# A change to a kernel

A Trainium2 kernel in Tile for eight cores. Each change is traced through the code before it is run; then its result is given, and at the end why.

## The inputs

From the reference program:

~~~python
D_MODEL = 1024
BATCH = 1
SEQ = 256
DEPTH = 2
HEAD_DIM = 64
D_MIX = D_MODEL
DN_HEADS = 6
DN_WIDTH = DN_HEADS * HEAD_DIM
FX_HEADS = 6
FX_WIDTH = FX_HEADS * HEAD_DIM
POOL_GROUPS = 4
POOL_WIDTH = D_MIX - DN_WIDTH - FX_WIDTH
POOL_GROUP_DIM = POOL_WIDTH // POOL_GROUPS
POOL_WINDOWS = (2, 4, 8, 16)
CONV_WIDTH = 4
DN_CHUNK = 64
FX_BLOCK = 128
D_FF = 2816
N_EXPERTS = 8
TOP_K = 2
D_FF_EXPERT = 1536
N_DENSE = (DEPTH + 1) // 2
N_MOE = DEPTH // 2
EPS = 1e-6
N_IN = 4 * DN_WIDTH + 2 * DN_HEADS + 3 * FX_WIDTH + FX_HEADS + POOL_WIDTH
kernel_name = 'hybrid_deltanet_fox_pool_moe'
F32 = jnp.float32
_drawn_inputs = setup_float32
def setup_float32(seed: int = 0) -> dict:
    key = jax.random.key(0)
    ks = list(jax.random.split(key, 32))
    counter = [0]
    def nk():
        counter[0] += 1
        return ks[counter[0] - 1]
    def nrm(shape, scale):
        return scale * jax.random.normal(nk(), shape, F32)
    def gain(shape):
        return 1.0 + nrm(shape, 0.05)
    L = DEPTH
    x = nrm((BATCH, SEQ, D_MODEL), 1.0)
    norm1 = gain((L, D_MODEL))
    w_in = nrm((L, D_MODEL, N_IN), D_MODEL ** -0.5)
    dn_conv = nrm((L, CONV_WIDTH, 3 * DN_WIDTH), CONV_WIDTH ** -0.5)
    dn_a_log = jnp.log(jax.random.uniform(nk(), (L, DN_HEADS), F32, 1.0, 16.0))
    dt0 = jnp.exp(jax.random.uniform(nk(), (L, DN_HEADS), F32, math.log(1e-3), math.log(1e-1)))
    dn_dt_bias = dt0 + jnp.log(-jnp.expm1(-dt0))
    dn_onorm = gain((L, HEAD_DIM))
    fx_qnorm = gain((L, HEAD_DIM))
    fx_knorm = gain((L, HEAD_DIM))
    fx_f_bias = 2.0 + nrm((L, FX_HEADS), 0.5)
    pool_w = nrm((L, POOL_GROUPS, POOL_GROUP_DIM, POOL_GROUP_DIM), POOL_GROUP_DIM ** -0.5)
    pool_scale = 1.0 + nrm((L, POOL_WIDTH), 0.1)
    w_out = nrm((L, D_MIX, D_MODEL), 0.5 * D_MIX ** -0.5)
    norm2 = gain((L, D_MODEL))
    ffn_gate = nrm((N_DENSE, D_MODEL, D_FF), D_MODEL ** -0.5)
    ffn_up = nrm((N_DENSE, D_MODEL, D_FF), D_MODEL ** -0.5)
    ffn_down = nrm((N_DENSE, D_FF, D_MODEL), 0.5 * D_FF ** -0.5)
    router = nrm((N_MOE, D_MODEL, N_EXPERTS), D_MODEL ** -0.5)
    moe_gate = nrm((N_MOE, N_EXPERTS, D_MODEL, D_FF_EXPERT), D_MODEL ** -0.5)
    moe_up = nrm((N_MOE, N_EXPERTS, D_MODEL, D_FF_EXPERT), D_MODEL ** -0.5)
    moe_down = nrm((N_MOE, N_EXPERTS, D_FF_EXPERT, D_MODEL), 0.5 * D_FF_EXPERT ** -0.5)
    return {'x': x, 'norm1': norm1, 'w_in': w_in, 'dn_conv': dn_conv, 'dn_a_log': dn_a_log,
            'dn_dt_bias': dn_dt_bias, 'dn_onorm': dn_onorm, 'fx_qnorm': fx_qnorm, 'fx_knorm': fx_knorm,
            'fx_f_bias': fx_f_bias, 'pool_w': pool_w, 'pool_scale': pool_scale, 'w_out': w_out,
            'norm2': norm2, 'ffn_gate': ffn_gate, 'ffn_up': ffn_up, 'ffn_down': ffn_down,
            'router': router, 'moe_gate': moe_gate, 'moe_up': moe_up, 'moe_down': moe_down}
def setup_float32(seed=0):
    import zlib
    import numpy as np
    out = dict(_drawn_inputs(seed))
    spreads = {}
    factors = {'fx_qnorm': 3.781, 'fx_knorm': 3.669}
    for name, (base, spread) in spreads.items():
        noise = np.random.default_rng([zlib.crc32(name.encode()), seed]).standard_normal(out[name].shape)
        drawn = base * np.exp(spread * noise) if base else spread * noise
        out[name] = __import__('jax').numpy.asarray(drawn.astype(out[name].dtype))
    for name, factor in factors.items():
        out[name] = (out[name] * factor).astype(out[name].dtype)
    return out
def setup_inputs():
    return {k: jnp.asarray(v).astype(jnp.bfloat16) for k, v in setup_float32(0).items()}
~~~

## The kernel

This version passes the check below. Parts that the changes do not touch are left out, as marked.

~~~python
import contextlib
import concourse.bass as bass
from concourse import mybir
F32 = mybir.dt.float32
BF = mybir.dt.bfloat16
I32 = mybir.dt.int32
AF = mybir.ActivationFunctionType
OP = mybir.AluOpType
AX = mybir.AxisListType
ET = mybir.EngineType
GROUPS = [list(range(8))]
AX8 = ("core_a", "core_b", "hbm")
EPS = 1e-6
NEG = -1.0e30
CLAMP = 40.0
LNEXP = "natural_log_exp_and_others"
def input_shard_spec():
    return {
        "w_out": (None, None, AX8),
        "ffn_gate": (None, None, AX8),
        "ffn_up": (None, None, AX8),
        "ffn_down": (None, AX8, None),
        "router": (None, AX8, None),
        "moe_gate": (None, AX8, None, None),
        "moe_up": (None, AX8, None, None),
        "moe_down": (None, AX8, None, None),
    }
def kernel(tc, ins, outs):
    nc = tc.nc
    with (
        tc.sbuf_pool(name="const", bufs=1) as cp,
        tc.sbuf_pool(name="work", bufs=1) as wp,
        tc.psum_pool(name="psum", bufs=2) as pp,
        nc.allow_low_precision("bf16 operands with fp32 accumulation"),
    ):
        with tc.manual_schedule(engines={ET.PE, ET.Activation, ET.DVE, ET.Pool}):
            _body(tc, nc, ins, outs[0], cp, wp, pp)
def _body(tc, nc, ins, out, cp, wp, pp):
    V, A, G, PE, SP = nc.vector, nc.scalar, nc.gpsimd, nc.tensor, nc.sync
    mm = PE.matmul
    def ct(shape, dt, name):
        return cp.tile(shape, dt, name=name)
    def wt(shape, dt, name, bufs=1):
        return wp.tile(shape, dt, name=name, tag=name, bufs=bufs)
    def ps(tag, shape, dt=F32):
        return pp.tile(shape, dt, name="ps_" + tag, tag=tag, bufs=1 if tag in ("c0", "c1") else 2)
    def rng(v, lo, hi):
        return nc.s_assert_within(v, lo, hi, skip_runtime_bounds_check_because="function of the core index in range(8)")
    def off(eng):
        pid = eng.partition_id()
        is6 = rng(eng.snap((pid * 43) >> 8), 0, 1)
        is7 = rng(eng.snap((pid + 1) >> 3), 0, 1)
        h = rng(eng.snap(pid - is6 - is7), 0, 5)
        return pid, is6, is7, h
    def spin(n, rhs=None, tag="pj"):
        w = 512 if rhs is None else 256
        p = ps(tag, [128, 512])
        for i in range(n):
            mm(p[:, 0:w], lhsT=warm[:, 0:128], rhs=warm[:] if rhs is None else rhs,
               start=True, stop=True)
# ... lines 61 to 64 left out
    A.dma_start(out=stg0[:], in_=ins["norm1"][0].rearrange("(k p) -> k p", p=128))
    A.preload_act_table_set(LNEXP)
    xtok = cp.tile([128, 2, 1024], BF, name="xtok", tag="ag", bufs=3)
    xsrc = ins["x"][0].rearrange("(b p) f -> p b f", p=128)
    for b in range(2):
        SP.dma_start(out=xtok[:, b, :], in_=xsrc[:, b, :])
    W3, W4 = [], []
    for l in range(2):
        W3.append(cp.tile([128, 8, 3, 128], BF, name=f"W3_{l}", tag=f"W3_{l}"))
# ... lines 74 to 76 left out
    def load_wab(l, e):
        e.dma_start(out=wab[:, l, :, 0:12], in_=wv[l][:, :, 1536:1548])
        e.dma_start(out=wab[:, l, :, 12:18], in_=wv[l][:, :, 2700:2706])
    load_wab(0, A)
    pb3 = ct([70, 3, 12], BF, "pb3")
    def load_pb3():
      for j, nm in enumerate(("dn_dt_bias", "dn_a_log", "fx_f_bias")):
        SP.dma_start(out=pb3[64:70, j, :], in_=ins[nm].rearrange("l h -> (l h)").unsqueeze(0).to_broadcast([6, 12]))
    pid, is6, is7, h = off(SP)
    def load_w3(l, b):
        if b == 0:
            o1 = h * 64 + is6 * (2706 - 320) + is7 * 128
            o2 = h * 64 + 1548 + is6 * (2770 - 1868) + is7 * 128
        else:
            o1 = h * 64 + 384 * b
            o2 = h * 64 + 1548 + 384 * b
        SP.dma_start(out=W3[l][:, :, b, 0:64], in_=wv[l][:, :, bass.ds(rng(SP.snap(o1), 0, 2898), 64)])
        SP.dma_start(out=W3[l][:, :, b, 64:128], in_=wv[l][:, :, bass.ds(rng(SP.snap(o2), 0, 2898), 64)])
    def load_w4(l):
        SP.dma_start(out=W4[l][:, :, 0:64], in_=wv[l][:, :, bass.ds(h * 64 + 1152, 64)])
# ... lines 97 to 101 left out
    SP.dma_start(out=stgA[0:8, :], in_=cv[:, 0, bass.ds(h * 64, 64)])
    SP.dma_start(out=stgA[8:16, :], in_=cv[:, 1, bass.ds(h * 64, 64)])
    SP.dma_start(out=stgA[16:24, :], in_=cv[:, 2, bass.ds(h * 64, 64)])
# ... lines 105 to 109 left out
    SP.dma_start(out=stag[0:2, 64:128], in_=ins["fx_qnorm"][:, :])
    SP.dma_start(out=stag[2:4, 64:128], in_=ins["fx_knorm"][:, :])
    SP.dma_start(out=stag[4:6, 0:64], in_=ins["dn_onorm"][:, :])
    SP.dma_start(out=stag[6:8, :], in_=ins["pool_scale"][:, bass.ds(is7 * 128, 128)])
    SP.dma_start(out=stag[8:10, :], in_=ins["norm1"][:, bass.ds(pid * 128, 128)])
    SP.dma_start(out=stag[10:12, :], in_=ins["norm2"][:, bass.ds(pid * 128, 128)])
    pw0 = ct([128, 2, 64], BF, "pw0")
    SP.dma_start(out=pw0[:], in_=ins["pool_w"][:, bass.ds(is7 * 2, 2)].rearrange("l g c d -> (g c) l d"))
    Wrb = ct([128, 8], BF, "Wrb")
    SP.dma_start(out=Wrb[:], in_=ins["router"][0])
    Wo = ct([128, 2, 8, 128], BF, "Wo")
    def load_wo(l):
        wo = ins["w_out"][l]
        SP.dma_start(out=Wo[0:64, l, 0:6, :], in_=wo[0:384, :].rearrange("(k p) c -> p k c", p=64))
        SP.dma_start(out=Wo[64:128, l, 0:6, :], in_=wo[384:768, :].rearrange("(k p) c -> p k c", p=64))
        SP.dma_start(out=Wo[:, l, 6:8, :], in_=wo[768:1024, :].rearrange("(k p) c -> p k c", p=128))
# ... lines 126 to 129 left out
    SP.dma_start(out=Wg[:], in_=ins["ffn_gate"][0].rearrange("(k p) c -> p k c", p=128))
    SP.dma_start(out=Wu[:], in_=ins["ffn_up"][0].rearrange("(k p) c -> p k c", p=128))
    SP.dma_start(out=Wd[:, 0:2, :], in_=ins["ffn_down"][0, 0:256, :].rearrange("(k p) c -> p k c", p=128))
    SP.dma_start(out=Wd[0:96, 2, :], in_=ins["ffn_down"][0, 256:352, :])
# ... lines 134 to 140 left out
    Md = ct([128, 12, 1024], BF, "Md")
# ... lines 142 to 144 left out
    def load_moe(k):
        SP.dma_start(out=Mg[:, k:k + 2, :], in_=mg[:, k:k + 2, :])
        SP.dma_start(out=Mu[:, k:k + 2, :], in_=mu[:, k:k + 2, :])
    SP.dma_start(out=Mg[:, 0:2, :], in_=mg[:, 0:2, :])
    def load_moe_mid():
        V.memset(Mg[0:1, 2:6:2, 0:1], 0.0)
        V.memset(Mu[0:1, 2:6:2, 0:1], 0.0)
        load_moe(2)
        load_moe(4)
    def load_moe_rest():
        V.memset(Mg[0:1, 6, 0:1], 0.0)
        V.memset(Mu[0:1, 0:8:6, 0:1], 0.0)
        V.memset(Md[0:1, 0:12:4, 0:1], 0.0)
        SP.dma_start(out=Mu[:, 0:2, :], in_=mu[:, 0:2, :])
        load_moe(6)
        for k in range(0, 12, 4):
            SP.dma_start(out=Md[:, k:k + 4, :], in_=md[:, k:k + 4, :])
# ... lines 162 to 168 left out
    R = slice(64, 70)
# ... lines 170 to 177 left out
    TLF = ct([128, 128], F32, "TLF")
# ... lines 179 to 206 left out
    ident = ct([128, 128], BF, "ident")
    V.tensor_scalar(ident[:], io_i[:], io_pf[:], None, OP.is_equal)
    identf = ct([128, 128], F32, "identf")
# ... lines 210 to 219 left out
    def ecol(i):
        return e6[R, i:i + 1]
    rc_ = ct([70, 16], F32, "rc_")
    def rcol(i):
        return rc_[R, i:i + 1]
# ... lines 225 to 244 left out
    def rsqrt(o, i, scale=1.0, post=-0.5):
        A.activation(o, i, AF.Ln, bias=epst[0:o.shape[0], :], scale=scale)
        A.activation(o, o, AF.Exp, scale=post)
    xT0 = cp.tile([128, 8, 256], BF, name="xT0", tag="ag", bufs=3)
    gT = ct([128, 8], F32, "gT")
    pg0 = ps("pj", [128, 8], BF)
    PE.transpose(pg0[:], stg0[:], ident[0:8, 0:8])
    V.tensor_copy(gT[:], pg0[:])
    junk = cp.tile([128, 8, 128], BF, name="junk", tag="agh", bufs=4)
# ... lines 254 to 257 left out
    for q, tag in enumerate(("c0", "c1", "fx", "pj")):
        px = ps(tag, [128, 2, 256], BF)
        for b in range(2):
            for k in range(2):
                PE.transpose(px[:, k, 128 * b:128 * b + 128],
                             xtok[:, b, (2 * q + k) * 128:(2 * q + k + 1) * 128], ident[:])
        for k in range(2):
            kk = 2 * q + k
            if kk not in (3, 5, 7):
                V.tensor_scalar(xT0[:, kk, :], px[:, k, :], gT[:, kk:kk + 1], None, OP.mult)
            else:
                A.activation(xT0[:, kk, :], px[:, k, :], AF.Copy, scale=gT[:, kk:kk + 1])
    def w4_cols(l):
        for j, (c0, s0) in enumerate(((hv, 0), (hv + 6, 1), (hv + 12, 2))):
            V.tensor_copy(W4[l][:, :, 64 + s0:70:3], wab[:, l, :, bass.ds(c0, 1)].to_broadcast([128, 8, 2]))
    spin(2)
    w4_cols(0)
    dg = wt([128, 2, 128], F32, "dg")
    for b in range(2):
        V.tensor_scalar(dg[:, b, :], identf[:], ss0[:, b:b + 1], 16.0 * 1024, OP.mult, OP.mult)
    pr0 = ps("fx", [128, 256])
    for b in range(2):
        mm(pr0[:, 128 * b:128 * b + 128], lhsT=onesr[:], rhs=dg[:, b, :], start=True, stop=True)
    r0 = wt([128, 256], F32, "r")
    A.copy(r0[:], pr0[:])
    def first_r():
        return r0
    win = ct([128, 1], F32, "win")
    ic16 = ct([128, 16], F32, "ic16")
# ... lines 287 to 289 left out
    V.tensor_scalar(rc_[R, 4:6], pt6[R, 0:2], rcol(0), None, OP.mult)
    V.scalar_tensor_tensor(rc_[R, 4:6], pt6[R, 4:6], rcol(10), rc_[R, 4:6], OP.mult, OP.add)
    V.tensor_scalar(win[:], sel[:, 1:2], 2.0, 2.0, OP.mult, OP.add)
    V.scalar_tensor_tensor(win[:], sel[:, 2:3], 4.0, win[:], OP.mult, OP.add)
    V.scalar_tensor_tensor(win[:], sel[:, 3:4], 8.0, win[:], OP.mult, OP.add)
    V.tensor_scalar(ic16[:], io_i[:, 0:16], 1.0, win[:], OP.add, OP.min)
    V.reciprocal(ic16[:], ic16[:])
    ea = ct([70, 2], F32, "ea")
    A.activation(ea[R, :], pt6[R, 2:4], AF.Exp)
    def rscales():
        for l in range(2):
            G.tensor_scalar(rcol(11 + l), ea[R, l:l + 1], ecol(0), -1.0, OP.mult, OP.mult)
            G.tensor_scalar(rcol(6 + l), ea[R, l:l + 1], ecol(3), -1.0, OP.mult, OP.mult)
            G.tensor_tensor(rcol(6 + l), rcol(6 + l), fb[R, :], OP.add)
    lmask = ct([128, 3, 128], BF, "lmask")
    for i, b in enumerate((2, 16)):
        vi = wt([128, 128], F32, "vi", 2)
        G.iota(vi[:], pattern=[[1, 128 // b], [0, b]], base=0, channel_multiplier=0,
               allow_small_or_imprecise_dtypes=True)
        G.tensor_scalar(lmask[:, 2 - 2 * i, :], vi[:], jf[:, i:i + 1], None, OP.is_equal)
    G.tensor_tensor(lmask[:, 1, :], lmask[:, 0, :], lmask[:, 2, :], OP.subtract)
    same16 = wt([128, 128], BF, "same16")
    G.tensor_copy(same16[:], lmask[:, 0, :])
    G.tensor_tensor(lmask[:, 0, :], ident[:], lmask[:, 2, :], OP.subtract)
    G.tensor_scalar(lmask[:, 2, :], same16[:], -1.0, 1.0, OP.mult, OP.add)
    cdiag = ct([64, 24, 64], BF, "cdiag")
    sA_ = ct([64, 24], F32, "sA_")
    def conv_cols():
        p = ps("c1", [64, 24], BF)
        PE.transpose(p[:], stgA[:], ident[0:24, 0:24])
        A.copy(sA_[:], p[:])
    def conv_diags(l):
        for b in (1, 0, 2):
            r = b * 8 + l * 4
            G.tensor_tensor(cdiag[:, r:r + 4, :], ident[0:64, 0:64].unsqueeze(1).to_broadcast([64, 4, 64]),
                            sA_[:, r:r + 4].unsqueeze(2).to_broadcast([64, 4, 64]), OP.mult)
    sT = ct([128, 12], F32, "sT")
    pls_ = ct([128, 2], F32, "pls_")
# ... lines 328 to 331 left out
    def pool_consts():
        G.tensor_copy(icnt[:], ic16[:, 15:16].to_broadcast([128, 256]))
        G.tensor_copy(icnt[:, 0:16], ic16[:])
    def late_params():
        p = ps("pj", [128, 12], BF)
        PE.transpose(p[:], stag[0:12, :], ident[0:12, 0:12])
        A.copy(sT[:], p[:])
        G.tensor_scalar(sT[:, 0:2], sT[:, 0:2], 0.125, None, OP.mult)
        G.tensor_scalar(onq[:], sT[0:64, 4:6], hsel[0:64, :], None, OP.mult)
        G.tensor_scalar(pls_[:], sT[:, 6:8], psel[:], None, OP.mult)
    def residual():
        pr = ps("c0", [128, 256])
        for b in range(2):
            mm(pr[:, b * 128:(b + 1) * 128], lhsT=xtok[:, b, bass.ds(pidp * 128, 128)], rhs=ident[:],
               start=True, stop=True)
        A.copy(res0[:], pr[:])
    io1 = ct([128, 128], F32, "io1")
    tri = ct([128, 128], BF, "tri")
    onesb = ct([128, 128], BF, "onesb")
    Wr = ct([128, 8], F32, "Wr")
    def moe_consts():
        G.tensor_scalar(io1[:], io_i[:], 1.0, None, OP.add)
        G.tensor_scalar(tri[:], io_i[:], io_pf[:], None, OP.is_ge)
        G.memset(onesb[:], 1.0)
        G.tensor_copy(Wr[:], Wrb[:])
    def exchange(sends, name):
        with multi([d for d, *_ in sends]) as send:
            for d, src, kind, pat in sends:
                send(d, src, kind, pat)
    @contextlib.contextmanager
    def multi(dsts):
        with tc.collective(replica_groups=GROUPS, shared_outs=[d[:] for d in dsts], sems=len(dsts)) as cc:
            sems, pend = list(cc.sems), []
            def send(d, src, kind, pat):
                sem = sems.pop(0)
                inc = cc.remote_dma_broadcast_einops(d[:], src, remote_sem=sem, **{kind: pat})
                pend.append((sem, inc, d))
            def wait():
                for sem, inc, d in pend:
                    cc.wait_inc(sem, inc, acquire=[d[:]])
                pend.clear()
            send.wait = wait
            yield send
            wait()
    def agtile(name):
        return cp.tile([128, 8, 256], BF, name=name, tag="ag", bufs=3)
    def allgather(src, name):
        dst = agtile(name)
        exchange([(dst, src, "repeat", "R p f -> S p R f")], name)
        return dst
    def share_x(res, gcol, name):
        xs = wt([128, 256], BF, "xs")
        V.tensor_scalar(xs[:], res[:], gcol, None, OP.mult)
        sq = wt([128, 256], BF, "sqs")
        A.activation(sq[:], res[:], AF.Square)
        p = ps("fx", [16, 256])
        mm(p[:], lhsT=ones16[:], rhs=sq[:], start=True, stop=True)
        ssr = wt([16, 256], BF, "ssr")
        V.tensor_copy(ssr[:], p[:])
        spin(3)
        spin(8, xs[:])
        dst = agtile(name)
        ssa = wt([128, 256], BF, "ssa")
        exchange([(dst, xs[:], "repeat", "R p f -> S p R f"),
                  (ssa, ssr[:], "repeat", "R p f -> S (R p) f")], name)
        return dst, ssa
    def row_rms(ssa):
        p = ps("fx", [128, 256])
        mm(p[:], lhsT=onesh[:], rhs=ssa[:], start=True, stop=True)
        r = wt([128, 256], F32, "r")
        rsqrt(r[:], p[:])
        return r
    D = slice(0, 64)
    H = slice(64, 128)
    JB = ((0, 256, 0), (256, 128, 128))
    def mixer(l, xT, rfun):
        pad = wt([128, 3, 260], BF, "pad")
        G.memset(pad[:, :, 0:4], 0.0)
        p4 = ps("pj", [70, 256])
        for k in range(8):
            if l and k == 4:
                r = rfun()
            mm(p4[:], lhsT=W4[l][:, k, :], rhs=xT[:, k, :], start=(k == 0), stop=(k == 7))
# ... lines 415 to 426 left out
        sz = wt([64, 256], F32, "sz")
        G.tensor_scalar(sz[:], t4[D, :], -CLAMP, None, OP.max)
        gz = wt([64, 256], F32, "gz")
        qk = wt([128, 2, 256], BF, "qk")
        vT = wt([128, 256], BF, "vT")
        val = wt([70, 256], F32, "val")
        XR, XL, XLb = (xrow[:, i, :] for i in range(3))
        pj = {}
        def proj(b, tag):
            pj[b] = ps(tag, [128, 256])
            for k in range(8):
                mm(pj[b][:], lhsT=W3[l][:, k, b, :], rhs=xT[:, k, :], start=(k == 0), stop=(k == 7))
        def scaled(b):
            V.tensor_tensor(pad[:, b, 4:260], pj[b][:], r[:], OP.mult)
        pc = {}
        sk = wt([64, 256], F32, "sk")
        sv = wt([64, 256], F32, "sv")
        sq = wt([64, 256], F32, "sq")
        def conv(b, tag):
            pc[b] = ps(tag, [64, 256])
            for tau in range(4):
                mm(pc[b][:], lhsT=cdiag[:, b * 8 + l * 4 + tau, :], rhs=pad[D, b, 1 + tau:257 + tau],
                   start=(tau == 0), stop=(tau == 3))
        def sig(t, i, src=None):
            A.activation(t, t if src is None else src, AF.Ln if i == 1 else AF.Exp, **(
                dict(bias=1.0) if i == 1 else dict(scale=-1.0)))
        def clamped(t, b):
            V.tensor_scalar(t, pc[b][:], -CLAMP, None, OP.max)
        sig(sz[:], 0)
        proj(1, "pj")
        scaled(1)
        G.tensor_copy(qk[H, 1, :], pad[H, 1, 4:260])
        V.tensor_scalar(rx[R, :], t4[R, :], rcol(2), rcol(4 + l), OP.mult, OP.add)
        proj(0, "c0")
        conv(1, "fx")
        scaled(0)
        G.tensor_copy(qk[H, 0, :], pad[H, 0, 4:260])
# ... lines 464 to 466 left out
        for i in range(3):
            sig(sk[:], i)
        V.scalar_tensor_tensor(rx[R, :], rx[R, :], 0.0, ra[R, :], OP.max, OP.add)
        V.tensor_tensor_scan(val[R, :], keep[R, :], rx[R, :], 0.0, OP.mult, OP.add)
        proj(2, "c1")
        conv(0, "sx")
        A.activation(XR[R, :], val[R, :], AF.Identity, scale=rcol(6 + l), bias=rcol(8))
        sig(sz[:], 1)
        V.tensor_scalar(XLb[R, :], val[R, :], rcol(11 + l), rcol(15), OP.mult, OP.add)
        sqk = wt([128, 2, 256], BF, "sqk")
        V.tensor_tensor(qk[D, 1, :], sk[:], pc[1][:], OP.mult)
        V.tensor_tensor(sqk[:, 1, :], qk[:, 1, :], qk[:, 1, :], OP.mult)
        scaled(2)
        V.tensor_scalar(XL[R, :], val[R, :], rcol(11 + l), rcol(9), OP.mult, OP.add)
        A.activation(sq[:], pc[0][:], AF.Relu, bias=clampt[D, :])
        if l == 0:
            late_params()
            pool_consts()
        Z = 16
# ... lines 486 to 490 left out
        G.memset(sA[:, 0:1], 0.0)
        G.tensor_tensor(sA[:, 1:], xp[:, 1:], xp[:, 0:Z + 255], OP.add)
        for w, c in ((2, 1), (4, 2), (8, 3)):
            G.tensor_tensor(tA[:, w:], sA[:, 0:Z + 256 - w], sel[:, c:c + 1].to_broadcast([128, Z + 256 - w]), OP.mult)
            G.tensor_tensor(sA[:, w:], sA[:, w:], tA[:, w:], OP.add)
            if w == 2:
                G.tensor_copy(vT[H], pad[H, 2, 4:260])
# ... lines 498 to 500 left out
        def expo_mat(x_, lhs, js=(0, 1)):
            for j in js:
                c0, n, i0 = JB[j]
                mm(x_[:, c0:c0 + n], lhsT=lhs[:, 128 * j:128 * j + 128], rhs=XR[:, i0:i0 + n], start=True, stop=False)
                mm(x_[:, c0:c0 + 128], lhsT=ident[:], rhs=mP[:], start=False, stop=True)
        EA = wt([128, 512], BF, "EA")
        EP = wt([128, 384], BF, "EP")
        rn = wt([128, 2, 256], F32, "rn")
        qn = wt([128, 2, 256], BF, "qn")
        spin(2 if l else 4, tag="c0")
        pn1 = ps("pj", [128, 256])
        mm(pn1[:], lhsT=bd[:], rhs=sqk[:, 1, :], start=True, stop=True)
        XA = ps("c0", [128, 512])
        expo_mat(XA, XLb)
        conv(2, "fx")
        rsqrt(rn[:, 1, :], pn1[:])
        A.activation(EA[:, 0:384], XA[:, 0:384], AF.Exp)
        V.scalar_tensor_tensor(qn[:, 1, :], qk[:, 1, :], sT[:, 2 + l:3 + l], rn[:, 1, :], OP.mult, OP.mult)
        XP = ps("fx", [128, 512])
        KK = ps("pj", [128, 512])
        for j, (c0, n, i0) in enumerate(JB):
            mm(KK[:, c0:c0 + n], lhsT=qn[D, 1, 128 * j:128 * j + 128], rhs=qn[D, 1, i0:i0 + n], start=True, stop=True)
        A.activation(sq[:], sq[:], AF.Exp, scale=-1.0, bias=clampt[D, :])
        sig(sq[:], 1)
# ... lines 525 to 527 left out
        def diag(t):
            return t.rearrange("p (a b) -> p a b", a=2)[:, :, 0:128]
        def lm(i):
            return lmask[:, i, :].unsqueeze(1).to_broadcast([128, 2, 128])
        Sl = wt([128, 3, 2, 128], BF, "Sl")
        EA0 = wt([128, 2, 128], BF, "EA0")
        V.tensor_tensor(EA0[:], diag(EA[:]), lm(0), OP.mult)
        V.tensor_tensor(Sl[:, 0], diag(KK[:]), EA0[:], OP.mult)
        S = wt([128, 2, 256], BF, "S")
        Sf = S[:].rearrange("p a b -> p (a b)")
        V.scalar_tensor_tensor(Sf[:, 0:384], KK[:, 0:384], -1.0, EA[:, 0:384], OP.mult, OP.mult)
        def masked(i):
            V.tensor_tensor(Sl[:, i], S[:, :, 0:128], lm(i), OP.mult)
# ... lines 541 to 544 left out
        PT = wt([128, 2, 256], BF, "PT")
# ... lines 546 to 552 left out
        FT = wt([128, 3, 128], BF, "FT")
# ... lines 554 to 558 left out
        def scores(qb, early):
            n = 128 * (qb + 1)
            if early:
                sc[qb] = ps("sx", [128, 256])
                mm(sc[qb][:, 0:n], lhsT=TLF[:], rhs=XR[:, 0:n], start=True, stop=False)
                mm(sc[qb][:, n - 128:n], lhsT=ident[:], rhs=mF[:], start=False, stop=False)
            else:
                mm(sc[qb][:, 0:n], lhsT=qn[H, 0, 128 * qb:128 * qb + 128], rhs=qn[H, 1, 0:n], start=False, stop=True)
        def rowmax(qb):
            n = 128 * (qb + 1)
            V.tensor_reduce(nmx[:, qb:qb + 1], sc[qb][:, 0:n], AX.X, OP.max, negate=True)
        def expo(qb):
            n = 128 * (qb + 1)
            A.activation(pe[:, qb, 0:n], sc[qb][:, 0:n], AF.Exp, bias=nmx[:, qb:qb + 1], accum_out=rs[:, qb:qb + 1])
        def norm(qb):
            V.reciprocal(rs[:, qb:qb + 1], rs[:, qb:qb + 1])
            V.tensor_scalar(rd[:, qb, :], ident[:], rs[:, qb:qb + 1], None, OP.mult)
        def after_0():
            V.tensor_tensor(qk[D, 0, :], sq[:], pc[0][:], OP.mult)
            V.tensor_tensor(sqk[:, 0, :], qk[:, 0, :], qk[:, 0, :], OP.mult)
            sig(sv[:], 1)
            sig(sz[:], 2)
            G.tensor_tensor(gz[:], sz[:], t4[D, :], OP.mult)
            expo_mat(XP, XL, (0,))
            pb = ps("pj", [128, 2])
            for j in range(2):
                mm(pb[:, j:j + 1], lhsT=XR[:, 128 * j:128 * j + 128], rhs=bcol[:], start=True, stop=True)
            st["pb"] = pb
        def after_a1():
            pn0 = ps("pj", [128, 256])
            mm(pn0[:], lhsT=bd[:], rhs=sqk[:, 0, :], start=True, stop=True)
            sig(sv[:], 2)
            A.activation(beta[:], st["pb"][:], AF.Exp)
            A.activation(rn[:, 0, :], pn0[:], AF.Ln, bias=epst[:])
            masked(2)
        def after_b1():
            V.tensor_tensor(vT[D], sv[:], pc[2][:], OP.mult)
            expo_mat(XP, XL, (1,))
            A.activation(rn[:, 0, :], rn[:, 0, :], AF.Exp, scale=-0.5)
            p = ps("pj", [128, 128], BF)
            PE.transpose(p[:], S[:, 0, 128:256], ident[:])
            V.tensor_copy(L10[:], p[:])
        def after_c1():
            V.scalar_tensor_tensor(qn[:, 0, :], qk[:, 0, :], sT[:, l:l + 1], rn[:, 0, :], OP.mult, OP.mult)
            A.activation(EP[:], XP[:, 0:384], AF.Exp)
            ptv = ps("pj", [128, 2, 128], BF)
            for j in range(2):
                PE.transpose(ptv[:, j, :], vT[:, 128 * j:128 * j + 128], ident[:])
            st["ptv"] = ptv
            scores(0, True)
        def after_d1():
            scores(1, False)
            for j in range(2):
                V.tensor_scalar(Rv[:, j, :], st["ptv"][:, j, 0:64], beta[:, j:j + 1], None, OP.mult)
            A.copy(Vf[:], st["ptv"][:, :, 64:128])
        def after_a2():
            scores(0, False)
            QK = ps("pj", [128, 512])
            for j, (c0, n, i0) in enumerate(JB):
                mm(QK[:, c0:c0 + n], lhsT=qn[D, 1, 128 * j:128 * j + 128], rhs=qn[D, 0, i0:i0 + n],
                   start=True, stop=True)
            rowmax(1)
            V.tensor_tensor(PT[:, 1, 0:128], QK[:, 256:384], EP[:, 256:384], OP.mult)
            st["QK"] = QK
        def after_b2():
            expo(1)
            rowmax(0)
            V.tensor_tensor(PT[:, 0, :], st["QK"][:, 0:256], EP[:, 0:256], OP.mult)
            st["py"] = ps("pj", [128, 256])
            mm(st["py"][:], lhsT=pw[:, l, :], rhs=yp[:], start=True, stop=True)
        def after_c2():
            expo(0)
            norm(1)
        def after_d2():
            A.activation(plm[:], st["py"][:], AF.Copy, scale=pls_[:, l:l + 1])
        def stage(n, build, name, bufs=1):
            out_ = []
            for d in range(2):
                p = ps(f"c{d}", [128, n, 128])
                build(p, d)
                t = wt([128, n, 128], BF, f"{name}{d}", bufs)
                (V.tensor_copy if d == 0 else A.copy)(t[:], p[:])
                out_.append(t)
            for _ in range(2):
                mm(XP[:, 384:512], lhsT=warm[:, 0:128], rhs=warm[:, 0:128], start=True, stop=True)
            return out_
        def acc(o, *terms):
            for i, (a_, b_) in enumerate(terms):
                mm(o, lhsT=a_, rhs=b_, start=(i == 0), stop=(i == len(terms) - 1))
        I_ = ident[:]
        masked(1)
        scores(1, True)
        def b0(p, d):
            acc(p[:, 1, :], (I_, I_), (Sl[:, 0, d, :], I_))
            acc(p[:, 0, :], (I_, I_), (I_, Sl[:, 0, d, :]))
        T = stage(2, b0, "xy", 2)
        after_0()
        for g, hooks in ((1, (after_a1, after_b1, after_c1, after_d1)), (2, (after_a2, after_b2, after_c2, after_d2))):
            def ba(p, d):
                acc(p[:, 0, :], (Sl[:, g, d, :], T[d][:, 1, :]))
                acc(p[:, 1, :], (T[d][:, 1, :], Sl[:, g, d, :]))
            E1 = stage(2, ba, "e")
            hooks[0]()
            def bb(p, d):
                e, et = E1[d][:, 0, :], E1[d][:, 1, :]
                acc(p[:, 0, :], (et, e))
                acc(p[:, 1, :], (e, et))
                acc(p[:, 2, :], (I_, T[d][:, 0, :]), (e, T[d][:, 0, :]))
            E2 = stage(3, bb, "f")
            hooks[1]()
            def bc(p, d):
                e, et, ft = (E2[d][:, i, :] for i in range(3))
                acc(p[:, 0, :], (et, e))
                acc(p[:, 1, :], (I_, ft), (e, ft))
            E4 = stage(2, bc, "g")
            hooks[2]()
            def bd_(p, d):
                e, gt = E4[d][:, 0, :], E4[d][:, 1, :]
                acc(p[:, 0, :], (I_, gt), (e, gt))
                if g == 1:
                    acc(p[:, 1, :], (gt, I_), (gt, e))
            T = stage(2 if g == 1 else 1, bd_, "xy" if g == 1 else "xz", 2 if g == 1 else 1)
            hooks[3]()
        def fox0():
            ppt = ps("fx", [128, 3, 128])
            for i, (qb, k0) in enumerate(((0, 0), (1, 0), (1, 128))):
                mm(ppt[:, i, :], lhsT=pe[:, qb, k0:k0 + 128], rhs=rd[:, qb, :], start=True, stop=True)
            V.tensor_copy(FT[:], ppt[:])
        def fox():
            pf = ps("fx", [128, 256])
            mm(pf[H, :], lhsT=Vf[:, 0, :], rhs=FT[:, 0:2, :].rearrange("p a b -> p (a b)"), start=True, stop=False)
            mm(pf[H, 128:256], lhsT=Vf[:, 1, :], rhs=FT[:, 2, :], start=False, stop=True)
            st["pf"] = pf
        U = wt([128, 2, 64], BF, "U")
        pu = ps("c0", [128, 64])
        mm(pu[:], lhsT=T[0][:, 0, :], rhs=Rv[:, 0, :], start=True, stop=True)
        V.tensor_copy(U[:, 0, :], pu[:])
        norm(0)
        pw_ = ps("c1", [128, 128])
        mm(pw_[:], lhsT=L10[:], rhs=T[1][:, 0, :], start=True, stop=True)
        WT = wt([128, 128], BF, "WT")
        A.copy(WT[:], pw_[:])
        pu = ps("c0", [128, 64])
        mm(pu[:], lhsT=T[1][:, 0, :], rhs=Rv[:, 1, :], start=True, stop=False)
        mm(pu[:], lhsT=WT[:], rhs=U[:, 0, :], start=False, stop=True)
        V.tensor_copy(U[:, 1, :], pu[:])
        fox0()
        pos_ = [ps("pj", [64, 128]) for _ in range(2)]
        mm(pos_[0][:], lhsT=U[:, 0, :], rhs=PT[:, 0, 0:128], start=True, stop=True)
        mm(pos_[1][:], lhsT=U[:, 0, :], rhs=PT[:, 0, 128:256], start=True, stop=False)
        osq = wt([64, 256], BF, "osq")
        og = wt([64, 256], F32, "sk")
        rno = wt([70, 256], F32, "ra")[0:64, :]
        pn2 = [ps(t, [64, 128]) for t in ("c0", "c1")]
        A.activation(osq[:, 0:128], pos_[0][:], AF.Square)
        mm(pos_[1][:], lhsT=U[:, 1, :], rhs=PT[:, 1, 0:128], start=False, stop=True)
        mm(pn2[0][:], lhsT=bd2[:], rhs=osq[:, 0:128], start=True, stop=True)
        A.activation(osq[:, 128:256], pos_[1][:], AF.Square)
        mm(pn2[1][:], lhsT=bd2[:], rhs=osq[:, 128:256], start=True, stop=True)
        fox()
        th = [slice(0, 128), slice(128, 256)]
        for b in range(2):
            A.activation(rno[:, th[b]], pn2[b][:], AF.Ln, bias=epst[0:64])
        for b in range(2):
            A.activation(rno[:, th[b]], rno[:, th[b]], AF.Exp, scale=nhsel[D, :])
        for b in range(2):
            V.scalar_tensor_tensor(og[:, th[b]], pos_[b][:], onq[:, l:l + 1], gz[:, th[b]], OP.mult, OP.mult)
            V.tensor_tensor(og[:, th[b]], og[:, th[b]], plm[D, th[b]], OP.add)
        V.scalar_tensor_tensor(snd[H], st["pf"][H], hsel[H], plm[H], OP.mult, OP.add)
        for b in range(2):
            V.tensor_tensor(snd[D, th[b]], og[:, th[b]], rno[:, th[b]], OP.mult)
        spin(6)
        spin(6, snd[:])
        return snd
    def wout(l, o, res, name):
        p = ps("c0", [128, 256])
        for k in range(8):
            mm(p[:], lhsT=Wo[:, l, k, :], rhs=o[:, k, :], start=(k == 0), stop=(k == 7))
        nres = ct([128, 256], F32, name)
        V.tensor_tensor(nres[:], p[:], res[:], OP.add)
        return nres
    snd = mixer(0, xT0, first_r)
    residual()
    o = allgather(snd[:], "o0")
    res1 = wout(0, o, res0, "res1")
    xT, ssa = share_x(res1, sT[:, 10:11], "xg1")
    moe_consts()
    hid = wt([128, 3, 256], BF, "hid")
    c0 = 0
    r = None
    for j, n in enumerate((128, 128, 96)):
        pg = ps("pj", [128, 256])
        pu = ps("sx", [128, 256])
        for k in range(8):
            mm(pg[0:n], lhsT=Wg[:, k, c0:c0 + n], rhs=xT[:, k, :], start=(k == 0), stop=(k == 7))
        if r is None:
            r = row_rms(ssa)
            A.preload_act_table_set("silu_and_others")
        for k in range(8):
            mm(pu[0:n], lhsT=Wu[:, k, c0:c0 + n], rhs=xT[:, k, :], start=(k == 0), stop=(k == 7))
        if j == 0:
            load_moe_mid()
        g = wt([128, 256], F32, "g", 2)
        V.tensor_tensor(g[0:n], pg[0:n], r[0:n], OP.mult)
        e = wt([128, 256], BF, "e", 2)
        A.activation(e[0:n], g[0:n], AF.Silu)
        u = wt([128, 256], BF, "u", 2)
        V.tensor_tensor(u[0:n], pu[0:n], r[0:n], OP.mult)
        V.tensor_tensor(hid[0:n, j, :], e[0:n], u[0:n], OP.mult)
        c0 += n
    A.preload_act_table_set(LNEXP)
    res2 = ct([128, 256], F32, "res2")
    parts = [cp.tile([128, 8, 128], BF, name=f"part{t}", tag="agh", bufs=4) for t in range(2)]
    rcs = [cp.tile([128, 8, 128], BF, name=f"rc0{t}", tag="agh", bufs=4) for t in range(2)]
    pds = {}
    def down(t, c0, js):
        if js[0] == 0:
            pds[t, c0] = ps({(0, 0): "c1", (0, 4): "fx", (1, 0): "pj", (1, 4): "sx"}[t, c0], [128, 4, 128])
        for j in js:
            n = (128, 128, 96)[j]
            for c in range(4):
                mm(pds[t, c0][:, c, :], lhsT=Wd[0:n, j, 128 * (c0 + c):128 * (c0 + c) + 128],
                   rhs=hid[0:n, j, 128 * t:128 * t + 128], start=(j == 0 and c == 0), stop=(j == 2 and c == 3))
    with multi(rcs) as send:
        down(0, 0, (0, 1))
        down(0, 4, (0, 1))
        down(1, 0, (0, 1))
        for t in range(2):
            down(t, 0, (2,))
            A.copy(parts[t][:, 0:4, :], pds[t, 0][:])
            down(t, 4, (0, 1, 2) if t else (2,))
            V.tensor_copy(parts[t][:, 4:6, :], pds[t, 4][:, 0:2, :])
            A.copy(parts[t][:, 6:8, :], pds[t, 4][:, 2:4, :])
            send(rcs[t], parts[t][:], "rearrange", "R p S f -> S p R f")
    w4_cols(1)
    conv_diags(1)
    spin(6)
    for t in range(2):
        p = ps(("c0", "c1")[t], [128, 128])
        for k in range(8):
            mm(p[:], lhsT=ident[:], rhs=rcs[t][:, k, :], start=(k == 0), stop=(k == 7))
        V.tensor_tensor(res2[:, 128 * t:128 * t + 128], p[:], res1[:, 128 * t:128 * t + 128], OP.add)
    xT, ssa = share_x(res2, sT[:, 9:10], "xg2")
    snd = mixer(1, xT, lambda: row_rms(ssa))
    o = allgather(snd[:], "o1")
    res3 = wout(1, o, res2, "res3")
    CAP = 96
    xgf = ct([128, 256], F32, "xgf")
    V.tensor_scalar(xgf[:], res3[:], sT[:, 11:12], None, OP.mult)
    xgb = wt([128, 256], BF, "xs")
    V.tensor_copy(xgb[:], xgf[:])
    sq3 = wt([128, 256], F32, "sq3")
    A.activation(sq3[:], res3[:], AF.Square)
    spin(5)
    pls = ps("pj", [128, 2, 9])
    for b in range(2):
        mm(pls[:, b, 0:8], lhsT=xgf[:, 128 * b:128 * b + 128], rhs=Wr[:], start=True, stop=True)
        mm(pls[:, b, 8:9], lhsT=sq3[:, 128 * b:128 * b + 128], rhs=onesr[:, 0:1], start=True, stop=True)
    lgs = wt([128, 2, 9], F32, "lgs")
    A.copy(lgs[:], pls[:])
    l6 = ct([128, 8, 18], F32, "l6")
    x6 = cp.tile([128, 8, 2, 128], BF, name="x6", tag="ag", bufs=3)
    with multi([l6, x6]) as send:
        send(l6, lgs[:].rearrange("p a b -> p (a b)"), "repeat", "R p f -> S p R f")
        ptx = ps("c1", [128, 2, 128], BF)
        for b in range(2):
            PE.transpose(ptx[:, b, :], xgb[:, 128 * b:128 * b + 128], ident[:])
        xs3 = wt([128, 2, 128], BF, "xs3")
        V.tensor_copy(xs3[:], ptx[:])
        send(x6, xs3[:], "repeat", "R p b f -> S p R b f")
        spin(5)
    lgt = ct([128, 2, 9], F32, "lgt")
    V.tensor_reduce(lgt[:].rearrange("p a b -> p (a b)"), l6[:].rearrange("p r f -> p f r"), AX.X, OP.add)
    rcl = ct([128, 2], F32, "rcl")
    A.activation(rcl[:].unsqueeze(2), lgt[:, :, 8:9], AF.Ln, bias=epst[:], scale=16.0)
    A.activation(rcl[:], rcl[:], AF.Exp, scale=-0.5)
    m8 = ct([128, 2, 8], F32, "m8")
    for b in range(2):
        V.max(m8[:, b, :], lgt[:, b, 0:8])
    mine = ct([128, 2, 1], F32, "mine")
    V.tensor_copy(mine[:], lgt[:, :, bass.ds(pidv, 1)])
    inm = ct([128, 2], F32, "inm")
    V.tensor_tensor(inm[:].unsqueeze(2), mine[:], m8[:, :, 1:2], OP.is_ge)
    inb = ct([128, 2], BF, "inb")
    V.tensor_copy(inb[:], inm[:])
    pcs = ps("fx", [128, 3])
    mm(pcs[:, 0:1], lhsT=tri[:], rhs=inb[:, 0:1], start=True, stop=True)
    mm(pcs[:, 1:2], lhsT=tri[:], rhs=inb[:, 1:2], start=True, stop=False)
    mm(pcs[:, 1:2], lhsT=onesb[:], rhs=inb[:, 0:1], start=False, stop=True)
    mm(pcs[:, 2:3], lhsT=onesb[:], rhs=inb[:, 0:1], start=True, stop=False)
    mm(pcs[:, 2:3], lhsT=onesb[:], rhs=inb[:, 1:2], start=False, stop=True)
    spin(3)
    pos = ct([128, 2], F32, "pos")
    V.tensor_copy(pos[:], pcs[:, 0:2])
    cnt = ct([1, 1], I32, "cnt")
    V.tensor_copy(cnt[:], pcs[0:1, 2:3])
    mr = ct([128, 2], F32, "mr")
    V.tensor_tensor(mr[:], inm[:], rcl[:], OP.mult)
    d3 = ct([128, 2, 2], F32, "d3")
    den = ct([128, 2, 1], F32, "den")
    gate = ct([128, 2], F32, "gate")
    late = cp.tile([128, 8, 3, 128], BF, name="late", tag="W3_0")
    latef = late[:].rearrange("p a b c -> p (a b c)")
    over = []
    resT = ct([128, 256], F32, "resT")
    def token_major():
        prt = ps("fx", [128, 2, 128])
        for b in range(2):
            mm(prt[:, b, :], lhsT=res3[:, 128 * b:128 * b + 128], rhs=identf[:], start=True, stop=True)
        A.copy(resT[:], prt[:].rearrange("p a b -> p (a b)"))
    def gates():
        V.tensor_tensor(d3[:, :, 0:1], mine[:], m8[:, :, 0:1], OP.subtract)
        V.tensor_tensor(d3[:, :, 1:2], m8[:, :, 1:2], m8[:, :, 0:1], OP.subtract)
        for b in range(2):
            A.activation(d3[:, b, :], d3[:, b, :], AF.Exp, scale=rcl[:, b:b + 1])
        V.tensor_scalar(den[:], d3[:, :, 1:2], 1.0, None, OP.add)
        V.reciprocal(den[:], den[:])
        V.tensor_tensor(gate[:].unsqueeze(2), d3[:, :, 0:1], den[:], OP.mult)
        V.tensor_tensor(gate[:], gate[:], inm[:], OP.mult)
    def expert(base):
        po_ = pos
        if base:
            po_ = wt([128, 2], F32, "posb")
            V.tensor_scalar(po_[:], pos[:], -float(base), None, OP.add)
        Pm = wt([128, 2, CAP], BF, "Pm")
        for b in range(2):
            V.tensor_scalar(Pm[:, b, :], io1[:, 0:CAP], po_[:, b:b + 1], mr[:, b:b + 1], OP.is_equal, OP.mult)
        xgs = wt([128, 8, CAP], BF, "xgs")
        for q in range(2):
            p = ps(("pj", "sx")[q], [128, 4, CAP])
            for k in range(4):
                for b in range(2):
                    mm(p[:, k, :], lhsT=x6[:, 4 * q + k, b, :], rhs=Pm[:, b, :], start=(b == 0), stop=(b == 1))
            (A.copy if q else V.tensor_copy)(xgs[:, 4 * q:4 * q + 4, :], p[:])
        if not base:
            gates()
        A.preload_act_table_set("silu_and_others")
        Pg = wt([128, 2, CAP], BF, "Pg")
        for b in range(2):
            V.tensor_scalar(Pg[:, b, :], io1[:, 0:CAP], po_[:, b:b + 1], gate[:, b:b + 1], OP.is_equal, OP.mult)
        PgT = wt([CAP, 2, 128], BF, "PgT")
        hm = latef[:, 0:12 * CAP].rearrange("p (a b) -> p a b", a=12)
        ym = latef[:, 1536:2560]
        for j in range(0, 12, 2):
            pg = ps("pj", [128, 2, CAP])
            pu = ps("sx", [128, 2, CAP])
            for w_, p in ((Mg, pg), (Mu, pu)):
                for i in range(2):
                    for k in range(8):
                        mm(p[:, i, :], lhsT=w_[:, k, 128 * (j + i):128 * (j + i) + 128], rhs=xgs[:, k, :],
                           start=(k == 0), stop=(k == 7))
            e = wt([128, 2, CAP], BF, "em", 2)
            A.activation(e[:], pg[:], AF.Silu)
            V.tensor_tensor(hm[:, j:j + 2, :], pu[:], e[:], OP.mult)
            if j == 4:
                ppg = ps("fx", [CAP, 2, 128], BF)
                for b in range(2):
                    PE.transpose(ppg[:, b, :], Pg[:, b, :], ident[:])
                V.tensor_copy(PgT[:], ppg[:])
                if not base:
                    token_major()
                    over.append(nc.values_load(cnt[0:1, 0:1], engines=[ET.PE, ET.Activation, ET.DVE, ET.Pool, ET.SP],
                                               min_val=0, max_val=256))
        for q in range(2):
            p = ps(("c1", "fx")[q], [CAP, 512])
            for j in range(12):
                mm(p[:], lhsT=hm[:, j, :], rhs=Md[:, j, 512 * q:512 * q + 512], start=(j == 0), stop=(j == 11))
            if q:
                A.copy(ym[0:CAP, 512:768], p[:, 0:256])
                V.tensor_copy(ym[0:CAP, 768:1024], p[:, 256:512])
            else:
                V.tensor_copy(ym[0:CAP, 0:512], p[:])
        for b in range(2):
            pq = []
            for q in range(2):
                p = ps(("pj", "sx")[q], [128, 4, 128])
                mm(p[:].rearrange("p a b -> p (a b)"), lhsT=PgT[:, b, :], rhs=ym[0:CAP, 512 * q:512 * q + 512],
                   start=True, stop=True)
                pq.append(p)
            yield pq
    pms = [cp.tile([128, 8, 128], BF, name=f"pm{b}", tag="agh", bufs=4) for b in range(2)]
    rcs = [cp.tile([128, 8, 128], BF, name=f"rc1{b}", tag="agh", bufs=4) for b in range(2)]
    fin = ct([128, 2, 128], BF, "fin")
    fo_t = cp.tile([128, 8, 3, 128], BF, name="fo_t", tag="W3_1")
    fo_f = fo_t[:].rearrange("p a b c -> p (a b c)")
    fos = [fo_f[:, 1024 * b:1024 * b + 1024].rearrange("p (k c) -> p k c", k=8) for b in range(2)]
    with multi(rcs + fos) as send:
        for b, pq in enumerate(expert(0)):
            V.tensor_copy(pms[b][:, 0:4, :], pq[0][:])
            A.copy(pms[b][:, 4:8, :], pq[1][:])
        with tc.If(over[0] > CAP):
            for base in (CAP, 2 * CAP):
                for b, pq in enumerate(expert(base)):
                    for q in range(2):
                        V.tensor_tensor(pms[b][:, 4 * q:4 * q + 4, :], pq[q][:], pms[b][:, 4 * q:4 * q + 4, :], OP.add)
        for b in range(2):
            send(rcs[b], pms[b][:], "rearrange", "R p S f -> S p R f")
        send.wait()
        for b in range(2):
            p = ps(("c1", "fx")[b], [128, 128])
            for k in range(8):
                mm(p[:], lhsT=ident[:], rhs=rcs[b][:, k, :], start=(k == 0), stop=(k == 7))
            V.tensor_tensor(fin[:, b, :], p[:], resT[:, 128 * b:128 * b + 128], OP.add)
            send(fos[b], fin[:, b, :], "repeat", "R p f -> S p R f")
    for b in range(2):
        SP.dma_start(out=out[0, 128 * b:128 * b + 128, :], in_=fos[b][:].rearrange("p k c -> p (k c)"))
~~~

## The check

Each version is built for the chip and then run in the instruction-level simulator with its race detector on. The run must end, and the outputs must be finite and agree with the reference within bounds. A version can fail by a data race, a semaphore race, a deadlock, NaN or inf, wrong values, a read of memory that it has not written, or a refusal by the build. The simulator fills memory that was never written with NaN and refuses most reads of bytes that still belong to an earlier tile. Tile gives a tile its slot at its first write; tiles of one tag take their slots in the order in which the code first writes them, while other ready work may be reordered; a deadlock over slots is found when the kernel is built. The race detector takes semaphore waits and drains, with what follows from them, as order. Queue order serves between TensorE's matmuls and transposes, except in the row-tile case below; on another engine it does not order a compute instruction's write after an earlier compute instruction's read, whatever the distance. It also counts as data races, when nothing orders them, two engines on one PSUM bank and 32-partition quadrant, reads included; two matmuls from different row tiles of one tiling mode into one bank and quadrant; and two Pool instructions in which different Q7 cores both read or both write the same 16 partitions, the cores being counted from each operand's start partition. A wait on an engine's compute instruction covers its earlier compute instructions. Most reads of SBUF or PSUM bytes last written under another tensor's name are refused, padding included.

## Change 1, to the kernel above

~~~diff
--- before.py
+++ after.py
@@ -739,6 +739,7 @@
         return nres
     snd = mixer(0, xT0, first_r)
     residual()
+    spin(4)
     o = allgather(snd[:], "o0")
     res1 = wout(0, o, res0, "res1")
     xT, ssa = share_x(res1, sT[:, 10:11], "xg1")
@@ -841,17 +842,15 @@
     V.tensor_tensor(inm[:].unsqueeze(2), mine[:], m8[:, :, 1:2], OP.is_ge)
     inb = ct([128, 2], BF, "inb")
     V.tensor_copy(inb[:], inm[:])
-    pcs = ps("fx", [128, 3])
+    pcs = ps("fx", [128, 2])
     mm(pcs[:, 0:1], lhsT=tri[:], rhs=inb[:, 0:1], start=True, stop=True)
     mm(pcs[:, 1:2], lhsT=tri[:], rhs=inb[:, 1:2], start=True, stop=False)
     mm(pcs[:, 1:2], lhsT=onesb[:], rhs=inb[:, 0:1], start=False, stop=True)
-    mm(pcs[:, 2:3], lhsT=onesb[:], rhs=inb[:, 0:1], start=True, stop=False)
-    mm(pcs[:, 2:3], lhsT=onesb[:], rhs=inb[:, 1:2], start=False, stop=True)
     spin(3)
     pos = ct([128, 2], F32, "pos")
     V.tensor_copy(pos[:], pcs[:, 0:2])
     cnt = ct([1, 1], I32, "cnt")
-    V.tensor_copy(cnt[:], pcs[0:1, 2:3])
+    in8 = ct([128, 2, 8], BF, "in8")
     mr = ct([128, 2], F32, "mr")
     V.tensor_tensor(mr[:], inm[:], rcl[:], OP.mult)
     d3 = ct([128, 2, 2], F32, "d3")
@@ -860,12 +859,14 @@
     late = cp.tile([128, 8, 3, 128], BF, name="late", tag="W3_0")
     latef = late[:].rearrange("p a b c -> p (a b c)")
     over = []
-    resT = ct([128, 256], F32, "resT")
-    def token_major():
-        prt = ps("fx", [128, 2, 128])
-        for b in range(2):
-            mm(prt[:, b, :], lhsT=res3[:, 128 * b:128 * b + 128], rhs=identf[:], start=True, stop=True)
-        A.copy(resT[:], prt[:].rearrange("p a b -> p (a b)"))
+    cntf = ct([1, 1], F32, "cntf")
+    def crowd():
+        V.tensor_tensor(in8[:], lgt[:, :, 0:8], m8[:, :, 1:2].to_broadcast([128, 2, 8]), OP.is_ge)
+        pc8 = ps("fx", [128, 8])
+        for b in range(2):
+            mm(pc8[:], lhsT=onesb[:], rhs=in8[:, b, :], start=(b == 0), stop=(b == 1))
+        V.tensor_reduce(cntf[:], pc8[0:1, :], AX.X, OP.max)
+        V.tensor_copy(cnt[:], cntf[:])
     def gates():
         V.tensor_tensor(d3[:, :, 0:1], mine[:], m8[:, :, 0:1], OP.subtract)
         V.tensor_tensor(d3[:, :, 1:2], m8[:, :, 1:2], m8[:, :, 0:1], OP.subtract)
@@ -875,7 +876,13 @@
         V.reciprocal(den[:], den[:])
         V.tensor_tensor(gate[:].unsqueeze(2), d3[:, :, 0:1], den[:], OP.mult)
         V.tensor_tensor(gate[:], gate[:], inm[:], OP.mult)
-    def expert(base):
+    pga = cp.tile([CAP, 8, 2, 128], BF, name="pga", tag="ag", bufs=3)
+    rcs = [cp.tile([CAP, 8, 64], BF, name=f"rc1{h}", tag="agh", bufs=4) for h in range(2)]
+    fin = ct([128, 2, 128], BF, "fin")
+    fo_t = cp.tile([128, 8, 3, 128], BF, name="fo_t", tag="W3_1")
+    fo_f = fo_t[:].rearrange("p a b c -> p (a b c)")
+    fos = [fo_f[:, 1024 * b:1024 * b + 1024].rearrange("p (k c) -> p k c", k=8) for b in range(2)]
+    def expert(base, send):
         po_ = pos
         if base:
             po_ = wt([128, 2], F32, "posb")
@@ -915,50 +922,51 @@
                 for b in range(2):
                     PE.transpose(ppg[:, b, :], Pg[:, b, :], ident[:])
                 V.tensor_copy(PgT[:], ppg[:])
+                send(pga, PgT[:], "repeat", "R p b f -> S p R b f")
                 if not base:
-                    token_major()
+                    crowd()
                     over.append(nc.values_load(cnt[0:1, 0:1], engines=[ET.PE, ET.Activation, ET.DVE, ET.Pool, ET.SP],
                                                min_val=0, max_val=256))
-        for q in range(2):
-            p = ps(("c1", "fx")[q], [CAP, 512])
+        yv = ym[0:CAP, :].rearrange("p (h s f) -> p h s f", h=2, s=8)
+        for h, s0, n, tag in ((0, 0, 8, "c1"), (1, 0, 4, "fx"), (1, 4, 4, "c0")):
+            p = ps(tag, [CAP, n, 64])
             for j in range(12):
-                mm(p[:], lhsT=hm[:, j, :], rhs=Md[:, j, 512 * q:512 * q + 512], start=(j == 0), stop=(j == 11))
-            if q:
-                A.copy(ym[0:CAP, 512:768], p[:, 0:256])
-                V.tensor_copy(ym[0:CAP, 768:1024], p[:, 256:512])
-            else:
-                V.tensor_copy(ym[0:CAP, 0:512], p[:])
-        for b in range(2):
-            pq = []
-            for q in range(2):
-                p = ps(("pj", "sx")[q], [128, 4, 128])
-                mm(p[:].rearrange("p a b -> p (a b)"), lhsT=PgT[:, b, :], rhs=ym[0:CAP, 512 * q:512 * q + 512],
-                   start=True, stop=True)
-                pq.append(p)
-            yield pq
-    pms = [cp.tile([128, 8, 128], BF, name=f"pm{b}", tag="agh", bufs=4) for b in range(2)]
-    rcs = [cp.tile([128, 8, 128], BF, name=f"rc1{b}", tag="agh", bufs=4) for b in range(2)]
-    fin = ct([128, 2, 128], BF, "fin")
-    fo_t = cp.tile([128, 8, 3, 128], BF, name="fo_t", tag="W3_1")
-    fo_f = fo_t[:].rearrange("p a b c -> p (a b c)")
-    fos = [fo_f[:, 1024 * b:1024 * b + 1024].rearrange("p (k c) -> p k c", k=8) for b in range(2)]
-    with multi(rcs + fos) as send:
-        for b, pq in enumerate(expert(0)):
-            V.tensor_copy(pms[b][:, 0:4, :], pq[0][:])
-            A.copy(pms[b][:, 4:8, :], pq[1][:])
-        with tc.If(over[0] > CAP):
-            for base in (CAP, 2 * CAP):
-                for b, pq in enumerate(expert(base)):
-                    for q in range(2):
-                        V.tensor_tensor(pms[b][:, 4 * q:4 * q + 4, :], pq[q][:], pms[b][:, 4 * q:4 * q + 4, :], OP.add)
-        for b in range(2):
-            send(rcs[b], pms[b][:], "rearrange", "R p S f -> S p R f")
+                mm(p[:], lhsT=hm[:, j, :],
+                   rhs=Md[:, j, :].rearrange("p (s h f) -> p h s f", s=8, h=2)[:, h, s0:s0 + n, :],
+                   start=(j == 0), stop=(j == 11))
+            (A.copy if h else V.tensor_copy)(yv[:, h, s0:s0 + n, :], p[:])
+            if s0 + n == 8:
+                send(rcs[h], yv[:, h], "rearrange", "R p S f -> S p R f")
         send.wait()
-        for b in range(2):
-            p = ps(("c1", "fx")[b], [128, 128])
-            for k in range(8):
-                mm(p[:], lhsT=ident[:], rhs=rcs[b][:, k, :], start=(k == 0), stop=(k == 7))
-            V.tensor_tensor(fin[:, b, :], p[:], resT[:, 128 * b:128 * b + 128], OP.add)
+        po = {(b, h): ps(("pj", "sx")[b], [128, 64]) for b in range(2) for h in range(2)}
+        for b, h in po:
+            if not base:
+                mm(po[b, h][:], lhsT=res3[:, 128 * b:128 * b + 128], rhs=identf[:, 64 * h:64 * h + 64],
+                   start=True, stop=False)
+        for h in range(2):
+            for b in range(2):
+                for e_ in range(8):
+                    mm(po[b, h][:], lhsT=pga[:, e_, b, :], rhs=rcs[h][:, e_, :],
+                       start=(base > 0 and e_ == 0), stop=(e_ == 7))
+        return po
+    def store():
+        for b in range(2):
+            SP.dma_start(out=out[0, 128 * b:128 * b + 128, :], in_=fos[b][:].rearrange("p k c -> p (k c)"))
+    with multi([pga] + rcs + fos) as send:
+        po = expert(0, send)
+        for b in range(2):
+            for h in range(2):
+                (V.tensor_copy if b else A.copy)(fin[:, b, 64 * h:64 * h + 64], po[b, h][:])
             send(fos[b], fin[:, b, :], "repeat", "R p f -> S p R f")
-    for b in range(2):
-        SP.dma_start(out=out[0, 128 * b:128 * b + 128, :], in_=fos[b][:].rearrange("p k c -> p (k c)"))
+    store()
+    with tc.If(over[0] > CAP):
+        for base in (CAP, 2 * CAP):
+            with multi([pga] + rcs) as send:
+                po = expert(base, send)
+                for b, h in po:
+                    f = fin[:, b, 64 * h:64 * h + 64]
+                    V.tensor_tensor(f, po[b, h][:], f, OP.add)
+        with multi(fos) as send:
+            for b in range(2):
+                send(fos[b], fin[:, b, :], "repeat", "R p f -> S p R f")
+        store()
~~~

### Trace

1. Hunks in order.
- `spin(4)` after `residual()`: four bf16 matmuls into one "pj" bank.
- `pcs` narrows to two columns and loses two matmuls and the old `cnt` copy. `in8` [128,2,8] bf16 is added.
- `token_major`/`resT` go. `crowd()` adds `cntf`, a [128,8] "fx" bank, a reduce and the `cnt` copy.
- `pga` [96,8,2,128] takes tag "ag". `rcs` become [96,8,64] on "agh". `fin`, `fo_t`, `fos` move up.
- `expert(base, send)` sends `PgT` at j==4, computes y in banks c1, fx, c0, sends two halves, waits, and combines into four "pj"/"sx" banks.
- The tail: one collective of five destinations, a store, then an `If` that opens its own collectives and stores again.

2. Does `spin(4)` collide with something live in "pj"? Inside `mixer`, `pos_` holds both "pj" slots, and `spin(6)` followed by `spin(6, snd[:])` already cycles those slots after the reads by `osq` and `og`. `spin(4)` takes the next turn; its bank is written by PE only and is never read. Each matmul has `start=True`, 512 fp32 columns, exactly one bank.

3. `pcs`: column 0 is one matmul with start and stop. Column 1 has start on `tri`, then `onesb` with start=False. The start on column 1 clears the bank's written bits but not the data, as the Trainium skill says of PSUM accumulation, and column 0 needs no further add. `pos` reads 0:2, both written.

4. `cnt`: who writes it before `values_load`? `crowd()` runs on the line before, and its last instruction is `V.tensor_copy(cnt[:], cntf[:])`. `in8` compares `lgt[:, :, 0:8]` with the second maximum broadcast to [128,2,8], giving exact 0/1 in bf16. `onesb` as lhsT sums the 128 partitions; b=0 starts, b=1 accumulates. So `pc8[0:1, :]` holds eight counts of at most 256, and the max goes to fp32 and then int32. VectorE reading PSUM with one tensor input is legal. Tag "fx": `ppg` takes one slot, `pc8` the other, and the y tile then takes the slot of `ppg`, which is free after `PgT` is copied.

5. Do all cores branch alike, now that collectives sit inside `tc.If(over[0] > CAP)`? The old `cnt` was this core's own expert, so it could differ. The new one is a maximum over all eight experts from `lgt`, reduced from `l6`, which every core receives complete and in rank order. The values are identical on every core, so the branch is uniform and no core waits for an absent peer.

6. Slots. "ag", three of 4096 bytes: xtok 0, xT0 1, o0 2, xg1 1, xg2 0, o1 2, x6 1, pga 0. `pga` is 8*2*128*2 = 4096 bytes and displaces xg2, whose last readers are in mixer 1. `x6` keeps slot 1 while `expert` reads it. "agh", four slots: junk 0, part0 1, part1 2, rc00 3, rc01 0, rc10 1, rc11 2. The new tiles displace the parts, whose sends ended long before; 1024 bytes fit in 2048. The same program on every core gives the same remote addresses. SBUF falls by `resT`'s 1024 bytes against some tens added.

7. y. For h=0: n=8, `p` is [96,8,64] = 512 columns, one bank in c1. For h=1: n=4 twice, 256 columns in fx and in c0. rhs is `Md[:, j, :]` split as (s=8, h=2, f=64) and taken as [128,n,64] with step 128 over s. Contraction is 128 partitions against `hm[:, j, :]` [128,96]. Column (s,h,f) is feature 128s+64h+f. `yv[:, h, s0:s0+n, :]` covers s 0..7 for both halves; `ym` is columns 1536:2560 of `latef` and `hm` ends at 1152, so they do not overlap. c0 and c1 have one buffer each: last users are `wout` and `ptx`, both evacuated.

8. Sends. `pga` from `PgT` [96,2,128] with "R p b f -> S p R b f" gives [96,8,2,128], the form used for `x6`. `rcs[h]` from [96,8,64] with "R p S f -> S p R f" gives sender-indexed [96,8,64]. Both halves are fully written before the `s0 + n == 8` send: for h=1 this is only after s0=4. Semaphores: five destinations, one each. `send.wait()` drains pga, rc10, rc11 and clears `pend`; the exit waits for the two `fos`. No two transfers share a semaphore.

9. Combine. Four `po` tiles, two per tag, tags of two buffers: each has its own bank, so does an open group lose bits to another's start? No, separate banks. For base 0, `res3` block b against `identf[:, 64h:64h+64]` starts with fp32, giving [token, feature]; then e_=0..7 add `pga[:, e_, b, :]` [96,128] times `rcs[h][:, e_, :]` [96,64] with start False and stop at 7. For base 96 and 192 the start is at e_=0. Mixed fp32 and bf16 in one group already occurs in `expo_mat`, and K=96 after K=128 in `down`; both start at row 0. The write order for base>0 is (0,0),(1,0),(0,1),(1,1), which per tag keeps the allocation order.

10. Values. Expert e's gate matrix and output pair under the same rank index. Empty slots have zero `Pm`, so x, silu and y are zero and finite. Each token's two gates times y, summed over eight experts, plus the residual, equal the former sum; rounding to bf16 now falls on y instead of on the gated product, a comparable error.

11. `fin`: ScalarE reads the two "pj" banks and VectorE the two "sx" banks, while PE may still write others; no shared bank. Both halves precede each `fos` send. Rebinding `h` at the end of `_body` changes the register name the load closures use, but every printed use runs earlier.

12. The overflow branch. New collectives name `pga`, `rcs`, `fos` as shared outputs, so Tile sees the tile accesses, including the stores' reads of `fos`; `fin` is read by a send and then added to under its own name. The second `store()` writes `out` again, leaning on Tile's tracking of DRAM writes. Whether a collective may be opened inside `If` is not settled: the Trainium skill does not say. The body probably does not run: mean load 64, capacity 96.

13. Ranking. No certain fault appears. The riskiest new access is the read of `pga` and `rcs` in the combine, closed by `send.wait()`; the next risk is collectives inside the `If`, whose uniformity is closed by the maximum in `crowd()`. The forecast is a pass, with a build refusal or a hang in the branch as the residue.

Verdict before the run: it passes the check (chance of passing: 77 in 100).

### Result

The version passed the check.

## Why change 1 passed

A near version failed with a data race:

~~~text
concourse.bass_interp.WorkerRaceCondition: Worker process crashed during simulation: 1 (exit code 1), 5 (exit code 1), 6 (exit code 1), 7 (exit code 1)
Worker 1 raised bass_rust.RaceCondition: Multi-core race on pga_1546: prior op issued by core 0, current op issued by core 0 (detected on core 0)
READ(pga_1546) without proper synchronization with prior op WRITE(pga_1546) that updates collective_2_88 to 20, but this READ only waited on collective_2_88 >= 16.
[cut]
~~~

From that version to this one:

~~~diff
--- before.py
+++ after.py
@@ -938,12 +938,14 @@
             if s0 + n == 8:
                 send(rcs[h], yv[:, h], "rearrange", "R p S f -> S p R f")
-        po = [ps(t, [128, 128]) for t in ("pj", "sx")]
-        for b in range(2):
+        send.wait()
+        po = {(b, h): ps(("pj", "sx")[b], [128, 64]) for b in range(2) for h in range(2)}
+        for b, h in po:
             if not base:
-                mm(po[b][:], lhsT=res3[:, 128 * b:128 * b + 128], rhs=identf[:], start=True, stop=False)
+                mm(po[b, h][:], lhsT=res3[:, 128 * b:128 * b + 128], rhs=identf[:, 64 * h:64 * h + 64],
+                   start=True, stop=False)
         for h in range(2):
             for b in range(2):
                 for e_ in range(8):
-                    mm(po[b][:, 64 * h:64 * h + 64], lhsT=pga[:, e_, b, :], rhs=rcs[h][:, e_, :],
+                    mm(po[b, h][:], lhsT=pga[:, e_, b, :], rhs=rcs[h][:, e_, :],
                        start=(base > 0 and e_ == 0), stop=(e_ == 7))
         return po
@@ -954,5 +956,6 @@
         po = expert(0, send)
         for b in range(2):
-            (V.tensor_copy if b else A.copy)(fin[:, b, :], po[b][:])
+            for h in range(2):
+                (V.tensor_copy if b else A.copy)(fin[:, b, 64 * h:64 * h + 64], po[b, h][:])
             send(fos[b], fin[:, b, :], "repeat", "R p f -> S p R f")
     store()
@@ -961,6 +964,7 @@
             with multi([pga] + rcs) as send:
                 po = expert(base, send)
-                for b in range(2):
-                    V.tensor_tensor(fin[:, b, :], po[b][:], fin[:, b, :], OP.add)
+                for b, h in po:
+                    f = fin[:, b, 64 * h:64 * h + 64]
+                    V.tensor_tensor(f, po[b, h][:], f, OP.add)
         with multi(fos) as send:
             for b in range(2):
~~~

The easiest place to break was the combine, where `mm(po[b, h][:], lhsT=pga[:, e_, b, :], rhs=rcs[h][:, e_, :]` reads buffers that all eight cores push into. The deciding rule is a settled fact about the tools: `cc.wait_inc(sem, inc, acquire=[d[:]])` stops no engine. It makes this core's later reads and writes of `d` wait for the count.

Position in the program therefore matters. Here `send.wait()` stands before the combine, so its matmuls depend on the full counts for `pga` and both `rcs`.

In the near version that line was absent. The only `wait()` ran when the `with multi(...)` block closed, after the matmuls had been written, so nothing bound them to the count. The message says this: a READ of `pga_1546` waited on `collective_2_88 >= 16`, while the WRITE brings it to 20. The 16 is likely an earlier count on that semaphore. The message does not say which `expert` call made the read.

The other edits in that diff split `po` into four tiles and bear on bank use, not on this race.

On a chip. No chip run of this version is shown, and a pass in the simulator leaves that open.

The trace in hindsight. The forecast was right. Steps 8 and 13 decided it: `send.wait()` acquires pga, rc10 and rc11 before the combine reads them. Step 8's "drains" holds only in that sense, since no engine stops there.

Two steps are false, without harm. Step 10 says that the rounding to bf16 now falls on y instead of on the gated product: y was already stored in the bf16 `ym` before, and the change only drops the second rounding, in `pms`. Step 6 lists the "agh" tiles in the order of their `tile()` calls, but a slot is given at the first write, and `parts[1]` is first written after `send(rcs[0], ...)`; so `rc00` comes before `part1`, and from that list it does not follow that the new tiles displace both parts. The earlier parts and `rcs` were all finished with by then. Recounted: five destinations in the tail's first collective, 4096 bytes for `pga`, 1024 for each `rcs`, four `po` tiles over two tags of two buffers, mean load 64.

Step 9's mixed-type precedent in `expo_mat` rests on the type of `xrow`, which is not printed; `scores`, with F32 `TLF` and BF `ident`, shows printed stationary types that differ. Step 6's "agh" order passes over left-out lines. Step 12's "probably does not run" is a guess.

The result settles that the build accepts collectives inside `tc.If`. It does not show whether the arm ran.

To carry over. When a change moves reads of pushed buffers inside the collective's own block, check that the `wait_inc` acquiring each buffer is written before its first read; one issued as the block closes covers only later accesses.
